# A change to a kernel

A Trainium2 kernel in Tile. Each change is traced through the code before it is run; then its result is given, and at the end why.

## The inputs

From the reference program:

~~~python
D_MODEL = 1024
BATCH = 1
SEQ = 256
DEPTH = 2
MIX_WIDTH = D_MODEL
MLA_HEADS = 8
MLA_V = (MIX_WIDTH // 2) // MLA_HEADS
MLA_NOPE = 64
MLA_ROPE = 32
MLA_Q_LORA = D_MODEL // 4
MLA_KV_LORA = D_MODEL // 8
FOX_HEADS = 8
FOX_HEAD_DIM = (MIX_WIDTH // 2) // FOX_HEADS
FOX_W = FOX_HEADS * FOX_HEAD_DIM
IN_SPLITS = (MLA_Q_LORA, MLA_KV_LORA, MLA_ROPE, FOX_W, FOX_W, FOX_W, FOX_HEADS)
IN_COLS = sum(IN_SPLITS)
Q_BLOCK = 128
ROPE_THETA = 10000.0
D_FF = D_MODEL * 7 // 2
N_EXPERTS = 8
TOP_K = 2
EPS = 1e-6
kernel_name = "hybrid_mla_fox_adaln_moe_trunk"
_drawn_inputs = setup_inputs
def setup_inputs(seed: int = 0) -> dict:
    key = jax.random.key(seed)
    ks = jax.random.split(key, 24)
    L, LD, LM = DEPTH, (DEPTH + 1) // 2, DEPTH // 2
    D, F, E = D_MODEL, D_FF, N_EXPERTS
    def nrm(k, shape, scale):
        return jax.random.normal(k, shape, jnp.float32) * scale
    def gain(k, shape):
        return 1.0 + 0.05 * jax.random.normal(k, shape, jnp.float32)
    positions = (jnp.arange(SEQ, dtype=jnp.int32)[None, :]
                 + jax.random.randint(ks[2], (BATCH, 1), 0, 1024, dtype=jnp.int32))
    return {
        "x": nrm(ks[0], (BATCH, SEQ, D), 1.0),
        "c": nrm(ks[1], (BATCH, D), 1.0),
        "positions": positions,
        "ada_w": nrm(ks[3], (L, D, 6 * D), 0.5 * D ** -0.5),
        "ada_b": nrm(ks[4], (L, 6 * D), 0.02),
        "attn_norm_g": gain(ks[5], (L, D)),
        "w_in": nrm(ks[6], (L, D, IN_COLS), D ** -0.5),
        "q_norm_g": gain(ks[7], (L, MLA_Q_LORA)),
        "w_uq": nrm(ks[8], (L, MLA_Q_LORA, MLA_HEADS * (MLA_NOPE + MLA_ROPE)), MLA_Q_LORA ** -0.5),
        "kv_norm_g": gain(ks[9], (L, MLA_KV_LORA)),
        "w_ukv": nrm(ks[10], (L, MLA_KV_LORA, MLA_HEADS * (MLA_NOPE + MLA_V)), MLA_KV_LORA ** -0.5),
        "fox_forget_b": jax.random.uniform(ks[11], (L, FOX_HEADS), jnp.float32, 1.0, 4.0),
        "mla_out_g": gain(ks[12], (L, MLA_HEADS * MLA_V)),
        "fox_out_g": gain(ks[13], (L, FOX_W)),
        "w_o": nrm(ks[14], (L, MIX_WIDTH, D), MIX_WIDTH ** -0.5),
        "ffn_norm_g": gain(ks[15], (L, D)),
        "dense_w_gate": nrm(ks[16], (LD, D, F), D ** -0.5),
        "dense_w_up": nrm(ks[17], (LD, D, F), D ** -0.5),
        "dense_w_down": nrm(ks[18], (LD, F, D), F ** -0.5),
        "router_w": nrm(ks[19], (LM, D, E), D ** -0.5),
        "moe_w_gate": nrm(ks[20], (LM, E, D, F), D ** -0.5),
        "moe_w_up": nrm(ks[21], (LM, E, D, F), D ** -0.5),
        "moe_w_down": nrm(ks[22], (LM, E, F, D), F ** -0.5),
        "final_norm_g": gain(ks[23], (D,)),
    }
def setup_inputs(seed=0):
    import zlib
    import numpy as np
    out = dict(_drawn_inputs(seed))
    spreads = {}
    factors = {'q_norm_g': 5.492, 'mla_out_g': 2.803, 'fox_out_g': 3.305}
    for name, (base, spread) in spreads.items():
        noise = np.random.default_rng([zlib.crc32(name.encode()), seed]).standard_normal(out[name].shape)
        drawn = base * np.exp(spread * noise) if base else spread * noise
        out[name] = __import__('jax').numpy.asarray(drawn.astype(out[name].dtype))
    for name, factor in factors.items():
        out[name] = (out[name] * factor).astype(out[name].dtype)
    return out
~~~

## The kernel

This version passes the check below. Parts that the changes do not touch are left out, as marked.

~~~python
import math
from collections import deque
from contextlib import ExitStack
from functools import partial
from itertools import islice
import numpy as np
import concourse.bass as bass
import concourse.tile as tile
from concourse import mybir
from concourse.bass import ds
from concourse._compat import with_exitstack
F32 = mybir.dt.float32
# ... lines 13 to 19 left out
P = 128
D = 1024
KD = D // P
S = 256
NB = S // P
H = 8
HD = 64
ROPE = 32
# ... lines 28 to 34 stand in the diff
EPS = 1e-6
MLA_SCALE = 96.0 ** -0.5
FOX_SCALE = 0.125
NEG = -1.0e30
CAP = P
# ... lines 40 to 42 left out
C_ALL = 772
RAW = 2048
RAW_BUFS = 8
SPLIT = 1024
GATES = (2, 5)
# ... lines 48 to 54 stand in the diff
AHEAD = (1, 2)
TWO_PI = 2.0 * math.pi
ROUND = 12582912.0
PI_IN = 3.1415925
def _two_pi_parts():
# ... lines 60 to 63 left out
class Stream:
    def __init__(self, nc, sources, pieces, raw_pool, split_pool, fold):
        self.nc, self.sources, self.pieces = nc, sources, pieces
        self.raw_pool, self.split_pool, self.fold = raw_pool, split_pool, fold
        self.left = [0] * len(sources)
        for u, *_ in pieces:
            self.left[u] += 1
        self.raw, self.pool_of, self.bufs = {}, {}, RAW_BUFS
        self.loaded = self.oldest = self.next_prep = 0
        self.prepped = self.given = self.released = 0
        self.ready, self.late, self.late_by = [], [], 6
        self.turns = [(split_pool, "whi", "wlo", SPLIT_BUFS)] * SPLIT_BUFS
        self.halves, self.held = [], {}
    def extend(self, raws, splits=()):
        for place in raws:
            self.pool_of[self.loaded] = place
            self.bufs += 1
            self.load()
        self.turns += splits
    def load(self, most=None):
        while self.oldest < len(self.sources) and not self.left[self.oldest]:
            self.raw.pop(self.oldest)
            self.oldest += 1
        while self.loaded < min(self.oldest + (most or self.bufs), len(self.sources)):
            src, n = self.sources[self.loaded]
            pool, tag = self.pool_of.setdefault(self.loaded, self.pool_of.get(self.loaded - self.bufs,
                                                                               (self.raw_pool, "raw")))
            t = pool.tile([P, RAW], F32, tag=tag, name=f"raw{self.loaded}")
            self.nc.sync.dma_start(t[:, :n], src)
# ... lines 93 to 101 stand in the diff
            done = self.fold(raw, *what)
            if done is not None and what[:2] in HELD:
                self.held[what[:2]] = done
            elif done is not None:
                self.late.append([done, self.late_by])
            self.used(u)
        else:
# ... lines 109 to 119 stand in the diff
        while len(self.ready) - len(self.halves) < n:
            u, raw, hi, lo = self.halves.pop(0)
            self.nc.vector.tensor_sub(lo, raw, hi.bitcast(F32))
            self.used(u)
    def used(self, u):
        self.left[u] -= 1
        self.load()
# ... lines 127 to 133 stand in the diff
            self.prep(lazy)
            n += 1
    def idle(self, most):
        self.released = self.given
        self.pump(most)
        self.settle()
    def settle(self, every=False):
        left = []
        for item in self.late:
# ... lines 143 to 145 left out
            else:
                item[1] -= 1
                left.append(item)
        self.late = left
    def get(self, n=1):
        self.settle()
        self.released = self.given
        self.pump(need=n)
        self.rest(n)
        self.given += n
        got, self.ready = self.ready[:n], self.ready[n:]
        assert len(got) == n
        return got if n > 1 else got[0]
@with_exitstack
def trunk_kernel(ctx: ExitStack, tc: tile.TileContext, x, c, positions, w_early, w_moe, router_w,
                 vecs, ada_b, final_g, consts, out):
    nc = tc.nc
    keep = ctx.enter_context(tc.tile_pool(name="keep", bufs=1))
    raw_pool = ctx.enter_context(tc.tile_pool(name="raws", bufs=RAW_BUFS))
    split_pool = ctx.enter_context(tc.tile_pool(name="splits", bufs=SPLIT_BUFS))
    tiny = ctx.enter_context(tc.tile_pool(name="tiny", bufs=2))
    row_pool = ctx.enter_context(tc.tile_pool(name="rowp", bufs=1))
    acc_pool = ctx.enter_context(tc.tile_pool(name="accs", bufs=1))
    qkv_pool = ctx.enter_context(tc.tile_pool(name="qkv", bufs=1, reuse_waits="tile"))
    gate_end = ctx.enter_context(ExitStack())
    gate_pool = gate_end.enter_context(tc.tile_pool(name="gate", bufs=1))
    psum = ctx.enter_context(tc.tile_pool(name="psum", bufs=1, space=bass.MemoryType.PSUM))
    ctx.enter_context(tc.manual_schedule())
    def scratch(shape, dtype, name):
        return tiny.tile(shape, dtype, tag="w2", name=name, bufs=4)
    def bank(tag, shape, name):
        return psum.tile(shape, F32, tag=tag, name=name, bufs={"A": 4, "B": 2, "C": 2}[tag])
    c_sb = keep.tile([P, KD], F32, name="c_sb")
    c_line = acc_pool.tile([1, D], F32, tag="acc", name="c_line")
# ... lines 180 to 204 left out
    def row(src, name, pool, at=0, n=D):
        t = pool.tile([P, n], F32, name=name)
        nc.gpsimd.dma_start(t, bass.AP(tensor=src.tensor, offset=src.offset + at, ap=[[0, P], [1, n]]))
        return t
    c_act = keep.tile([P, KD], F32, name="c_act")
    nc.scalar.activation(c_act, c_sb, AF.Silu)
    nc.scalar.activation(c_line, c_line, AF.Silu)
    fold_bank = ["B"]
    accs = {}
    def fold(w, l, section, k):
        if (l, section) == FIRST:
            ps = bank("A", [P, P], "ps_fold")
# ... lines 217 to 221 left out
        if section not in GATES:
            nc.vector.tensor_tensor_reduce(out=w, in0=w, in1=c_row, scale=1.0,
# ... lines 224 to 226 left out
        if k == 0:
            tag = "c_row" if (l, section) == HELD[-1] else "acc"
            accs[l, section] = acc_pool.tile([P, D], F32, tag=tag, name="acc")
            nc.vector.tensor_scalar(accs[l, section], w, c_act[:, k:k + 1], None, ALU.mult)
        else:
            acc = accs[l, section]
            nc.vector.scalar_tensor_tensor(acc, w, c_act[:, k:k + 1], acc, ALU.mult, ALU.add)
        if k < KD - 1:
            return None
        def done():
            def add(hf, ps):
                g = rows[l, section][:, hf * 512:hf * 512 + 512]
                nc.vector.tensor_add(g, g, ps)
            for hf in range(2):
                ps = bank(fold_bank[0], [P, 512], "ps_fold")
                nc.tensor.matmul(ps, ones, accs[l, section][:, hf * 512:hf * 512 + 512], start=True, stop=True)
                yield partial(add, hf, ps)
# ... lines 244 to 255 stand in the diff
    at = 0
    for parts in early_units():
        at += unit((w_early, at), parts)
    at = {}
    o = 0
    for e in range(E):
# ... lines 262 to 274 stand in the diff
        nc.tensor.matmul(out_, lh, rh, start=start, stop=False)
        nc.tensor.matmul(out_, lh, rl, start=False, stop=False)
        nc.tensor.matmul(out_, ll, rh, start=False, stop=stop)
    def square_sum(src, dst):
        j = scratch([P, 512], BF16, "junk")
        nc.scalar.activation(j, src, AF.Square, accum_out=dst)
    def row_r(ss, n, name, between=None):
        r = tiny.tile([P, 1], F32, name="r_" + name, bufs=4)
        part = eps
        for i in range(ss.shape[1] - 1):
            m = tiny.tile([P, 1], F32, name="rs_m", bufs=4)
            nc.vector.scalar_tensor_tensor(m, ss[:, i:i + 1], 1.0 / n, part, ALU.mult, ALU.add)
            part = m
        if between:
            between()
        nc.scalar.activation(r, ss[:, -1:], AF.Ln, scale=1.0 / n, bias=part)
# ... lines 291 to 296 left out
    def turned(src, b, dg, ps, pairs=NATURAL):
        for pair in pairs[:len(ps)]:
            for k in pair:
                nc.tensor.matmul(ps[k // 2][:, k % 2, b * P:(b + 1) * P], src[:, b, k * P:(k + 1) * P], dg,
                                 start=True, stop=True)
    def turned_x():
        ps = [bank(tag, [P, 2, S], "ps_nt") for tag in "CCBB"]
# ... lines 304 to 314 left out
    def split(hi, lo, src):
        nc.scalar.activation(hi, src, AF.Copy)
        nc.vector.tensor_sub(lo, src, hi.bitcast(F32))
    def modulated_T(l, at_g, sc, sh, ps, hi, lo):
# ... lines 319 to 321 left out
        for ks in PAIRS:
            hf = scratch([P, 2, S], F32, "hf")
            src = [(ps[k // 2][:, k % 2], a[:, k:k + 1], mod[l][:, sh * KD + k:sh * KD + k + 1]) for k in ks]
            nc.vector.tensor_scalar(hf[:, 0], *src[0], ALU.mult, ALU.add)
            nc.scalar.activation(hf[:, 1], src[1][0], AF.Identity, scale=src[1][1], bias=src[1][2])
            if rest:
                rest()
            c = slice(ks[0], ks[1] + 1, 2)
            nc.scalar.activation(hi[:, c], hf, AF.Copy)
            rest = partial(nc.vector.tensor_sub, lo[:, c], hf, hi[:, c].bitcast(F32))
        rest()
    def first_modulated_T(ps, hi, lo, steps):
        a = tiny.tile([P, KD], F32, name="a_col")
        k, rest = 0, None
        for n, bring in steps:
            bring(rest)
            c = slice(k, k + n)
# ... lines 339 to 344 left out
            nc.scalar.activation(hi[:, c], hf, AF.Copy)
            rest = partial(nc.vector.tensor_sub, lo[:, c], hf, hi[:, c].bitcast(F32))
# ... lines 347 to 349 left out
    def close(l, section, acc, parts, n, table=None, spare=None, pairs=PAIRS, early=0):
        ps = [bank(tag, [P, 2, S], "ps_nt") for tag in ("BCBC" if pairs is PAIRS else "BBCC")]
        rs, dg = [], []
        for b in range(NB):
            ss = tiny.tile([P, 2], F32, name="ss", bufs=4)
            for j in range(0 if b else early):
                for c in halves:
                    parts(j, b, c)
            for i, c in enumerate(halves):
                for j in range(0 if b else early, n):
                    parts(j, b, c)
                t = scratch([P, 512], F32, "gated")
                nc.vector.tensor_mul(t, acc[b][i], rows[l, section][:, c])
                nc.vector.tensor_add(x_sb[:, b, c], x_sb[:, b, c], t)
                square_sum(x_sb[:, b, c], ss[:, i:i + 1])
                if b and not i:
                    dg.append(diag(rs[0]))
            rs.append(row_r(ss, D, "x", ws.rest if b else None))
        dg.append(diag(rs[1]))
# ... lines 369 to 371 left out
        bank_was, fold_bank[0] = fold_bank[0], "A"
        for b in range(NB):
            turned(x_sb, b, dg[b], ps, pairs)
            for put in islice(sums, 1):
                ws.late.append([partial(tuple, (put,)), 2])
        fold_bank[0] = bank_was
        return ps, rs
    def rope_table():
        ang = scratch([P, S], F32, "ang")
        kf = scratch([P, S], F32, "kf")
        h = slice(64, P)
# ... lines 383 to 386 left out
        for part in _two_pi_parts():
            nc.vector.scalar_tensor_tensor(ang[h], kf[h], -part, ang[h], ALU.mult, ALU.add)
# ... lines 389 to 393 left out
    def column_products(hT_hi, hT_lo, ps):
        hi, lo = (x.rearrange("p (k m) -> p k m", k=KD) for x in ws.get())
        for k in range(KD):
            mm3(ps, hi[:, k], lo[:, k], hT_hi[:, k], hT_lo[:, k], k == 0, k == KD - 1)
    def first_products(hT_hi, hT_lo, pss, groups=PAIRS, late=False):
        both = [(ps, *(x.rearrange("p (k m) -> p k m", k=KD) for x in w)) for ps, w in zip(pss, ws.get(len(pss)))]
        for i, ks in enumerate(groups):
            first, last = i == 0, i == len(groups) - 1
            for ps, hi, lo in both:
                for k in ks:
# ... lines 404 to 406 left out
                    else:
                        nc.tensor.matmul(ps, lo[:, k], hT_hi[:, k], start=False, stop=False)
                if late:
                    for k in ks:
                        nc.tensor.matmul(ps, lo[:, k], hT_hi[:, k], start=False, stop=(last and k == ks[-1]))
            for ps, hi, lo in () if late else both:
                for k in ks:
                    nc.tensor.matmul(ps, hi[:, k], hT_lo[:, k], start=False, stop=(last and k == ks[-1]))
    def mixer(l, pool, ps_x, loads=None, steps=None):
# ... lines 416 to 429 left out
        ps_q = bank("A", [P, 2, S], "ps_q")
        ps_k = bank("A", [P, S], "ps_k")
        ps_g = bank("C", [P, S], "ps_g")
# ... lines 433 to 463 left out
        def norm_low_rank():
            yield
            ps_m = bank("B", [P, 2, S], "ps_m")
# ... lines 467 to 471 left out
            for m, n in enumerate((256, 128)):
# ... lines 473 to 483 left out
        aside.append(forget())
# ... lines 485 to 490 left out
        aside.append(norm_low_rank())
# ... lines 492 to 519 left out
        for kk in range(4):
            hi, lo = ws.get()
# ... lines 522 to 534 left out
        def latent():
# ... lines 536 to 540 left out
            for g in range(2):
                hi, lo = ws.get()
                hi = hi.rearrange("p (h k m) -> p h k m", h=4, k=2)
                lo = lo.rearrange("p (h k m) -> p h k m", h=4, k=2)
# ... lines 545 to 556 left out
            hi, lo = ws.get()
            hi = hi.rearrange("p (h m) -> p h m", h=H)
            lo = lo.rearrange("p (h m) -> p h m", h=H)
# ... lines 560 to 605 left out
        def group_T(g, between=None):
# ... lines 607 to 609 left out
            def high(kk, j):
                i = 4 * g + 2 * kk + j
                nc.scalar.activation(onT_hi[:, i], ps[kk][:, j], AF.Copy, scale=vec(l, V_OUT + i, 1))
# ... lines 613 to 623 left out
        acc = []
        def out_part(kd, w, b, c, start, stop):
            hi, lo = w
            t = slice(b * P, (b + 1) * P)
            mm3(acc[b][c.start // 512], onT_hi[:, kd, t], onT_lo[:, kd, t], hi[:, c], lo[:, c], start, stop)
        def out_first(kd):
            if not acc:
                acc.extend([bank("A", [P, 512], "ps_w") for _ in range(2)] for _ in range(NB))
            w = ws.get()
            for b in range(NB):
                for hf in range(2):
                    out_part(kd, w, b, halves[hf], kd == 4, False)
        n = len(heads)
        for i in range(len(AHEAD), n + 3):
# ... lines 638 to 645 left out
            if i >= 3:
# ... lines 647 to 649 left out
                if l and i == n + 2:
                    ws.extend([(qkv_pool, "v")])
            if l and i == n - 1:
                ws.extend([(qkv_pool, "q"), (qkv_pool, "k")])
# ... lines 654 to 663 left out
        last = ws.get(LAST)
        ws.settle(True)
        ws.pump(2, need=2)
        return close(l, 2, acc, lambda i, b, c: out_part(4 - LAST + i, last[i], b, c, False, i == LAST - 1), LAST,
                     "silu_and_others" if l == 0 else None, pairs=NATURAL if l else PAIRS)
    def dense(l, pool, ps_x):
# ... lines 670 to 672 left out
        acc = [[bank("A", [P, 512], "ps_d") for _ in range(2)] for _ in range(NB)]
        fold_bank[0] = "C"
        gs = {}
        def down(j, w, b, c):
            t = slice(b * P, (b + 1) * P)
            mm3(acc[b][c.start // 512], gs[j][0][:, t], gs[j][1][:, t], w[0][:, c], w[1][:, c], j == 0, j == NF - 1)
        for j in range(NF):
            if j:
                ps = bank("B", [P, 2, S], "ps_gu")
# ... lines 682 to 685 left out
            else:
                ps = bank("B", [P, S], "ps_gu"), bank("C", [P, S], "ps_gu")
                first_products(hT_hi, hT_lo, ps)
                ws.idle(4)
            if 0 < j < NF - LAST + 1:
                w = ws.get()
                for b in range(NB):
                    for hf in range(2):
                        down(j - 1, w, b, halves[hf])
# ... lines 695 to 698 left out
            nc.scalar.activation(s, ps[0], AF.Silu)
# ... lines 700 to 704 left out
        last = ws.get(LAST)
        ws.settle(True)
        ws.pump(1, need=2)
        nc.scalar.preload_act_table_set("natural_log_exp_and_others")
        fold_bank[0] = "B"
        return close(l, 5, acc, lambda i, b, c: down(NF - LAST + i, last[i], b, c), LAST, spare=(1, 2), early=LAST - 1)
    def experts(l, outer, ps_x, rs):
# ... lines 712 to 716 left out
        for dst, src in ((ident16, ident), (tri16, tri), (ones16, ones)):
            nc.gpsimd.tensor_copy(dst, src)
# ... lines 719 to 724 left out
        def pick(e):
            pk = outer.tile([P, NB, CAP], BF16, name="pick")
# ... lines 727 to 730 left out
            ps = bank("B", [P, S], "ps_b")
# ... lines 732 to 734 left out
            nc.scalar.activation(bt, ps, AF.Copy)
            back[e] = bt
            yield pk
        with tc.tile_pool(name="route", bufs=1, reuse_waits="tile") as pool:
            hT = pool.tile([P, KD, S], F32, name="rT")
            rest = [pool.tile([P, D], F32, name="rest", bufs=2) for _ in range(NB)]
            nc.scalar.activation(xn[0][:, 0], x_sb[:, 0], AF.Copy, scale=rs[0])
# ... lines 742 to 748 left out
            nc.scalar.activation(xn[0][:, 1], x_sb[:, 1], AF.Copy, scale=rs[1])
            for b in range(NB):
                nc.vector.scalar_tensor_tensor(rest[b], x_sb[:, b], rs[b], xn[0][:, b], ALU.mult,
                                               ALU.subtract)
                nc.scalar.activation(xn[1][:, b], rest[b], AF.Copy)
            ps = bank("A", [P, NB, P], "ps_r")
# ... lines 755 to 780 left out
            ps_p = bank("A", [P, 3, E], "ps_p")
# ... lines 782 to 795 left out
                of = outer.tile([P, 2, NB, E], F32, name="of")
# ... lines 797 to 807 left out
        with tc.tile_pool(name="moe", bufs=1, reuse_waits="tile") as pool:
            def gather(e, pk):
                for k0 in range(0, KD, 2):
                    hi = pool.tile([P, 2, CAP], F32R, name=f"xe_hi{k0}")
                    lo = pool.tile([P, 2, CAP], F32R, name=f"xe_lo{k0}")
                    ps = bank("B", [P, 2, CAP], "ps_g")
                    for j in range(2):
                        n = 0
                        for part in xn:
                            for b in range(NB):
                                nc.tensor.matmul(ps[:, j], part[:, b, (k0 + j) * P:(k0 + j + 1) * P],
                                                 pk[:, b], start=(n == 0), stop=(n == 5))
                                n += 1
                    hf = scratch([P, 2, CAP], F32, "hf")
                    for j in range(2):
                        k = k0 + j
                        nc.scalar.activation(hf[:, j], ps[:, j], AF.Identity, scale=a[:, k:k + 1],
                                             bias=shift_col(k))
                    split(hi, lo, hf)
                    xe[e] += [(hi[:, j], lo[:, j]) for j in range(2)]
                    yield
# ... lines 829 to 841 stand in the diff
                job = jobs.popleft() if jobs else None
                if job is not None:
                    job()
            def turn(pend):
                e, ch, act = pend
# ... lines 847 to 857 stand in the diff
                    for i in range(n):
                        nc.tensor.transpose(ps[:, i], act[:, (f0 + i) * P:(f0 + i + 1) * P], ident)
                    split(hi[:, :n], lo[:, :n], ps)
                    g += [(hi[:, i], lo[:, i]) for i in range(n)]
                    yield
            def down(pend):
                e, ch, g = pend
                if ch == 0:
                    y_ps[e] = [bank("C", [P, 512], "ps_y") for _ in range(2)]
                for f in range(NFC):
                    hi, lo = ws.get()
                    g_hi, g_lo = g[f]
                    last = ch == CH - 1 and f == NFC - 1
                    steps = [(hf, lh, w) for lh, w in ((g_hi, hi), (g_hi, lo), (g_lo, hi)) for hf in range(2)]
                    if last:
                        steps.sort(key=lambda s: s[0])
                    for hf, lh, w in steps:
                        nc.tensor.matmul(y_ps[e][hf], lh, w[:, hf * 512:(hf + 1) * 512],
                                         start=(ch == 0 and f == 0 and lh is g_hi and w is hi),
                                         stop=(last and lh is g_lo))
                    yield f
                    step()
            def finish(e):
# ... lines 881 to 885 left out
                def high(hf):
                    y[hf].append(scratch([P, 512], F32R, "y_hi"))
                    nc.scalar.activation(y[hf][1], y[hf][0], AF.Copy)
                def low(hf):
                    y[hf].append(scratch([P, 512], F32R, "y_lo"))
                    nc.vector.tensor_sub(y[hf][2], y[hf][0], y[hf][1].bitcast(F32))
                def scatter(b, hf):
                    ps = bank("B", [P, 512], "ps_sc")
                    t = slice(b * P, (b + 1) * P)
# ... lines 895 to 897 left out
                    nc.vector.scalar_tensor_tensor(xs, ps, gates[:, b, e:e + 1], xs, ALU.mult, ALU.add)
                steps = [[partial(f, hf) for f in (gated, high, low)] +
                         [partial(scatter, b, hf) for b in range(NB)] for hf in range(2)]
                (g0, h0, l0, *s0), (g1, h1, l1, *s1) = steps
                return [job for part in ((g0, h0), (l0, g1), s0[:1], s0[1:], (h1,), (l1,), s1[:1], s1[1:])
# ... lines 903 to 909 stand in the diff
                    nc.vector.tensor_mul(ts[hf], y_ps[e][hf], rows[l, 5][:, c])
                rs = []
                for b in range(NB):
                    ss = tiny.tile([P, 2], F32, name="ss", bufs=4)
                    for hf, c in enumerate(halves):
                        ps = bank("A", [P, 512], "ps_sc")
# ... lines 916 to 919 left out
                    rs.append(row_r(ss, D, "x"))
                for b in range(NB):
                    for c in halves:
# ... lines 923 to 925 left out
            pend = None
            ahead = gather(0, pk)
            next(ahead)
            next(ahead)
            next(picked)
# ... lines 931 to 937 stand in the diff
                        elif k == 5 and pend is not None:
# ... lines 939 to 965 stand in the diff
                        new = next(turned_)
                        product()
                        product()
                    for f in down(pend) if pend is not None else ():
                        if f >= 2:
# ... lines 971 to 977 stand in the diff
                    if ch == CH - 2 and e + 1 < E:
                        pk = next(picked)
                    pend = new
                while jobs:
                    step()
            for _ in turned_:
                pass
            fg = raw_pool.tile([P, RAW], F32, tag="raw", name="fg")[:, :D]
            nc.sync.dma_start(fg, bass.AP(tensor=final_g.tensor, offset=final_g.offset, ap=[[0, P], [1, D]]))
            for _ in down(pend):
                pass
            return last_rows(E - 1, fg)
    def overflow(l, hT, posm, gating, gates, most, late):
        n = nc.values_load(most[0:1, 0:1], min_val=0, max_val=S)
        with tc.If(n > CAP):
            gating()
            more = scratch([P, NB, E], F32, "more")
            nc.vector.scalar_tensor_tensor(more, posm, float(CAP), gates, ALU.is_ge, ALU.mult)
            wall = w_moe.rearrange("(e n) -> e n", e=E)
            def rows_of(e, o, n_):
                return wall[ds(e, 1), o:o + P * n_].rearrange("a (p n) -> p (a n)", p=P)
            with tc.For_i(0, E, 1) as e:
                acc = [[bank("A", [P, 512], "ps_oa") for _ in range(2)] for _ in range(NB)]
# ... lines 1001 to 1011 stand in the diff
                        ps = bank("B", [P, 2, S], "ps_og")
# ... lines 1013 to 1019 stand in the diff
                        s = scratch([P, S], F32, "osilu")
                        nc.scalar.activation(s, ps[:, 0], AF.Silu)
                        nc.vector.tensor_mul(s, s, ps[:, 1])
                        w = acc_pool.tile([P, D], F32, tag="c_row", name="od")
                        nc.sync.dma_start(w, src["d", f])
                        for hf in range(2):
                            for b in range(NB):
                                nc.tensor.matmul(acc[b][hf], s[:, b * P:(b + 1) * P],
                                                 w[:, hf * 512:(hf + 1) * 512],
                                                 start=(ch == 0 and f == 0),
                                                 stop=(ch == CH - 1 and f == NFC - 1))
                for b in range(NB):
                    for hf in range(2):
                        t = scratch([P, 512], F32, "ogated")
                        nc.vector.tensor_add(t, late[hf], rows[l, 5][:, hf * 512:hf * 512 + 512])
                        nc.vector.tensor_mul(t, acc[b][hf], t)
# ... lines 1036 to 1038 left out
    def gate_row(l, section):
        pool = gate_pool if section == 2 else row_pool
        rows[l, section] = pool.tile([P, D], F32, tag=f"gate{section}", name=f"gate{section}_{l}")
# ... lines 1042 to 1048 left out
    c_row = acc_pool.tile([P, D], F32, name="c_row")
# ... lines 1050 to 1054 left out
    for hf in range(2):
        ps = bank("A", [P, 512], "ps_c")
        c = slice(hf * 512, hf * 512 + 512)
        nc.tensor.matmul(ps, every, c_line[:, c], start=True, stop=True)
        nc.scalar.activation(c_row[:, c], ps, AF.Copy)
# ... lines 1060 to 1077 left out
    with tc.tile_pool(name="mix0", bufs=1, reuse_waits="tile") as pool:
        ps_x, _ = mixer(0, pool, ps_x, more_loads, steps)
    gate_row(1, 2)
    with tc.tile_pool(name="ffn0", bufs=1, reuse_waits="tile") as pool:
        ps_x, _ = dense(0, pool, ps_x)
    gate_row(1, 5)
    with tc.tile_pool(name="mix1", bufs=1, reuse_waits="tile") as pool:
# ... lines 1085 to 1095 stand in the diff
        out.append(x)
        upto = (i + 1) * len(folds) // len(pieces)
        out += folds[n:upto]
        n = upto
    return out
def ada(l, *sections):
    return [("ada", l, s, k) for s in sections for k in range(KD)]
def early_order():
    order = [("ada", 0, s, k) for k in range(KD) for s in (1, 0)]
    order[14:] = [("ada", 0, 0, KD - 1), ("in", 0, 0, 0), ("ada", 0, 1, KD - 1)]
    order.insert(10, ("in", 0, 0, 3))
    for l in range(DEPTH):
        into = [("in", l, u, m) for u, m in [(0, 3)] + [(u, m) for u in range(4) for m in range(3 + (u > 0))]]
        into = [y for y in into if y not in order]
        low = [("uq", l, 0), ("uq", l, 1), ("ukv", l)]
        wo = [("wo", l, k) for k in (4, 5, 6, 7, 0, 1, 2, 3)]
        if l == 0:
            order += into[:2] + woven(into[2:], ada(0, 4) + ada(0, 3)[:2]) + low + ada(0, 2) + wo[:4] + ada(0, 3)[2:] + wo[4:]
            ffn = []
            for j in range(NF):
                ffn += [("dg", j), ("du", j)]
                if 0 < j < NF - LAST + 1:
                    ffn.append(("dd", j - 1))
            order += woven(ffn, ada(0, 5) + ada(1, 2, 4, 1, 0, 3))
            order += [("dd", NF - LAST + i) for i in range(LAST)]
        else:
            order += into[:4] + woven(into[4:], ada(1, 5)) + low + wo
    return order
def early_units():
    units, half = [], {}
    alone = (("ukv", 0), ("ukv", 1), ("in", 0, 0, 3), ("in", 0, 0, 0), ("ada", 0, 0, KD - 1), ("ada", 0, 1, KD - 1))
    for x in early_order():
        kind = x[0] == "ada"
        if x in alone:
            units.append([x])
        elif kind in half:
            half.pop(kind).append(x)
        else:
            units.append([x])
# ... lines 1135 to 1148 stand in the diff
def lay_out(inputs):
    f = {k: np.asarray(v) for k, v in inputs.items()}
    def stationary(w):
        k, n = w.shape
        return w.reshape(k // P, P, n // P, P).transpose(2, 1, 0, 3)
# ... lines 1154 to 1156 left out
    part = {}
    for l in range(DEPTH):
        a = f["ada_w"][l].reshape(P, KD, 6, D)
        for _, _, s, k in ada(l, *range(6)):
            part["ada", l, s, k] = (a[:, k, s] if s in GATES else
# ... lines 1162 to 1166 left out
        for u, x in enumerate((np.concatenate([w[:, :384], misc], 1), w[:, 416:928], w[:, 928:1440])):
            for m, y in enumerate(stationary(x)):
                part["in", l, u, m] = y
        x = moving(w[:, 1440:1952])
        for m in range(4):
            part["in", l, 3, m] = x[2 * m:2 * m + 2].transpose(1, 0, 2)
        x = f["w_uq"][l].reshape(256, H, 96)
        x = np.concatenate([x, x[:, :, 80:96], x[:, :, 64:80]], 2).reshape(2, P, H, P).transpose(1, 2, 0, 3)
        for g in range(2):
            part["uq", l, g] = x[:, 4 * g:4 * g + 4]
        part["ukv", l] = f["w_ukv"][l]
        for k, y in enumerate(moving(f["w_o"][l])):
            part["wo", l, k] = y
    for name, x in (("dg", stationary(f["dense_w_gate"][0])), ("du", stationary(f["dense_w_up"][0])),
                    ("dd", moving(f["dense_w_down"][0]))):
        for j, y in enumerate(x):
            part[name, j] = y
    for e in range(E):
# ... lines 1185 to 1192 stand in the diff
        return np.concatenate([np.concatenate([part[x].reshape(P, -1) for x in u], 1).reshape(-1)
                               for u in units])
    w_early = joined(early_units())
    w_moe = joined([u for e in range(E) for ch in range(CH) for u in moe_units(e, ch)])
    def col(a):
# ... lines 1198 to 1225 left out
def kernel(**inputs):
# ... lines 1227 to 1231 left out
    for name, a in lay_out(inputs).items():
        a = np.ascontiguousarray(a)
        arrays[f"in_{name}_dram"] = a
        args.append(nc.dram_tensor(f"in_{name}_dram", a.shape, mybir.dt.from_np(a.dtype),
                                   kind="ExternalInput").ap())
    args.append(nc.dram_tensor("out_0_dram", (S, D), F32, kind="ExternalOutput").ap())
# ... lines 1238 to 1241 left out
~~~

## The check

Each version is built for the chip and then run in the instruction-level simulator with its race detector on. The run must end, and the outputs must be finite and agree with the reference within bounds. A version can fail by a data race, a semaphore race, a deadlock, NaN or inf, wrong values, a read of memory that it has not written, or a refusal by the build. The simulator fills memory that was never written with NaN and refuses most reads of bytes that still belong to an earlier tile. Tile gives a tile its slot at its first write; tiles of one tag take their slots in the order in which the code first writes them, while other ready work may be reordered; a deadlock over slots is found when the kernel is built.

## Change 1, to the kernel above

~~~diff
--- before.py
+++ after.py
@@ -28,7 +28,7 @@
 FF = 3584
 NF = FF // P
 E = 8
-CH = 4
+CH = 7
 FC = FF // CH
 NFC = FC // P
 DEPTH = 2
@@ -48,7 +48,7 @@
 FIRST = (0, 0)
 HELD = ((1, 2), (1, 5))
 SPLIT_BUFS = 4
-MORE_BUFS = 2
+MORE_BUFS = 1
 LAST = 2
 NATURAL = ((0, 1), (2, 3), (4, 5), (6, 7))
 PAIRS = ((0, 2), (1, 3), (4, 6), (5, 7))
@@ -93,9 +93,9 @@
             self.raw[self.loaded] = t
             self.loaded += 1
     def prep(self, lazy=False):
-        u, o, n, what = self.pieces[self.next_prep]
+        u, o, what = self.pieces[self.next_prep]
         self.load()
-        raw = self.raw[u][:, o:o + n]
+        raw = self.raw[u][:, o:o + SPLIT]
         i = self.next_prep
         self.next_prep += 1
         if what is not None:
@@ -109,11 +109,11 @@
             self.turns.append(self.turns.pop(0))
             pool, *tags, bufs = self.turns[-1]
             hi, lo = (pool.tile([P, SPLIT], F32R, tag=tag, name=f"w{i}", bufs=bufs) for tag in tags)
-            self.nc.scalar.activation(hi[:, :n], raw, AF.Copy)
+            self.nc.scalar.activation(hi, raw, AF.Copy)
             if not lazy:
                 self.rest(len(self.ready))
-            self.ready.append((hi[:, :n], lo[:, :n]))
-            self.halves.append((u, raw, hi[:, :n], lo[:, :n]))
+            self.ready.append((hi, lo))
+            self.halves.append((u, raw, hi, lo))
             self.prepped += 1
     def rest(self, n=None):
         n = len(self.ready) if n is None else n
@@ -127,7 +127,7 @@
     def pump(self, most=None, need=0, lazy=False):
         n = 0
         while self.next_prep < len(self.pieces) and (most is None or n < most):
-            if self.pieces[self.next_prep][3] is None:
+            if self.pieces[self.next_prep][2] is None:
                 ahead = len(self.turns) - (self.prepped >= self.given + need)
                 if self.prepped >= self.released + ahead:
                     break
@@ -244,12 +244,10 @@
         return done
     sources, pieces = [], []
     def unit(src, parts):
-        n = sum(size_of(y) for y in parts)
+        n = SPLIT * len(parts)
         sources.append((bass.AP(tensor=src[0].tensor, offset=src[0].offset + src[1], ap=[[n, P], [1, n]]), n))
-        o = 0
-        for y in parts:
-            place[y] = (len(sources) - 1, o)
-            o += size_of(y)
+        for i, y in enumerate(parts):
+            place[y] = (len(sources) - 1, i * SPLIT)
         return P * n
     place = {}
     order = early_order()
@@ -262,13 +260,13 @@
         for ch in range(CH):
             for parts in moe_units(e, ch):
                 at[parts[0]] = (w_moe, o, parts)
-                o += P * sum(size_of(y) for y in parts)
+                o += P * SPLIT * len(parts)
     for y in moe_order():
         if y in at:
             unit(at[y][:2], at[y][2])
         order.append(y)
     for y in order:
-        pieces.append((*place[y], size_of(y), y[1:] if y[0] == "ada" else None))
+        pieces.append((*place[y], y[1:] if y[0] == "ada" else None))
     ws = Stream(nc, sources, pieces, raw_pool, split_pool, fold)
     halves = (slice(0, 512), slice(512, 1024))
     def mm3(out_, lh, ll, rh, rl, start, stop):
@@ -829,13 +827,12 @@
             def wide(e, ps):
                 for k in range(KD):
                     xe_hi, xe_lo = xe[e][k]
-                    hi, lo = ws.get()
-                    n = FC // 2
+                    c = halves[k % 2]
+                    if k % 2 == 0:
+                        hi, lo = ws.get()
                     for lh, w in ((xe_hi, hi), (xe_hi, lo), (xe_lo, hi)):
-                        for hf in range(2):
-                            nc.tensor.matmul(ps[hf][:, :n], lh, w[:, hf * n:(hf + 1) * n],
-                                             start=(k == 0 and lh is xe_hi and w is hi),
-                                             stop=(k == KD - 1 and lh is xe_lo))
+                        nc.tensor.matmul(ps, lh, w[:, c], start=(k == 0 and lh is xe_hi and w is hi),
+                                         stop=(k == KD - 1 and lh is xe_lo))
                     yield k
             y_ps, jobs = {}, deque()
             def step():
@@ -847,11 +844,10 @@
                 g = []
                 yield e, ch, g
                 if (e, ch) == (E - 1, CH - 1):
-                    groups = [(f, min(f + 2, NFC), [pool.tile([P, 2, CAP], F32R, name=f"xe_{w}{f}")
-                                                    for w in ("hi", "lo")]) for f in range(0, NFC, 2)]
+                    groups = [(f, f + 2, [pool.tile([P, 2, CAP], F32R, name=f"xe_{w}{f}")
+                                          for w in ("hi", "lo")]) for f in range(0, NFC, 2)]
                 else:
-                    whole = [pool.tile([P, NFC, CAP], F32R, name=f"g_{w}") for w in ("hi", "lo")]
-                    groups = [(f, min(f + 4, NFC), [t[:, f:min(f + 4, NFC)] for t in whole]) for f in (0, 4)]
+                    groups = [(0, NFC, [pool.tile([P, NFC, CAP], F32R, name=f"g_{w}") for w in ("hi", "lo")])]
                 for f0, f1, (hi, lo) in groups:
                     n = f1 - f0
                     ps = bank("B", [P, n, P], "ps_gt")
@@ -903,7 +899,6 @@
                         for job in (*part, None)]
             def last_rows(e, fg):
                 o = out.rearrange("(b p) d -> p b d", p=P)
-                halves = [slice(i * 512, i * 512 + 512) for i in range(2)]
                 bt = back.pop(e)
                 ts = [scratch([P, 512], F32, "yt") for _ in range(2)]
                 for hf, c in enumerate(halves):
@@ -931,7 +926,7 @@
             jobs += [None] * 4 + puts + [gating]
             for e in range(E):
                 for ch in range(CH):
-                    pg = [bank("A", [P, 512], "ps_gate") for _ in range(2)]
+                    pg = bank("A", [P, FC], "ps_gate")
                     for k in wide(e, pg):
                         if (e, ch) == (0, 0) and k % 2:
                             next(ahead, None)
@@ -939,27 +934,25 @@
                             pend, *_ = turn(pend)
                         else:
                             step()
-                    n = FC // 2
                     act = pool.tile([P, FC], F32, name="act")
-                    for hf in range(2):
-                        nc.scalar.activation(act[:, hf * n:(hf + 1) * n], pg[hf][:, :n], AF.Silu)
+                    nc.scalar.activation(act, pg, AF.Silu)
                     if ch == CH - 2 and e + 1 < E:
                         picked = pick(e + 1)
                         next(picked)
                     if (e, ch) == (E - 1, CH - 1):
                         nc.scalar.preload_act_table_set("natural_log_exp_and_others")
-                    pu = [bank("A", [P, 512], "ps_up") for _ in range(2)]
+                    pu = bank("A", [P, FC], "ps_up")
                     ahead = gather(e + 1, pk) if ch == CH - 1 and e + 1 < E else iter(())
                     for k in wide(e, pu):
                         if k % 2:
                             next(ahead, None)
                         else:
                             step()
-                    halves = deque((act[:, hf * n:(hf + 1) * n], pu[hf][:, :n]) for hf in range(2))
+                    parts = deque(slice(c, c + FC // 2) for c in (0, FC // 2))
                     def product():
-                        if halves:
-                            h, up = halves.popleft()
-                            nc.vector.tensor_mul(h, h, up)
+                        if parts:
+                            c = parts.popleft()
+                            nc.vector.tensor_mul(act[:, c], act[:, c], pu[:, c])
                     new, turned_ = (e, ch, act), iter(())
                     if (e, ch) == (E - 1, CH - 1):
                         turned_ = turn(new)
@@ -971,7 +964,7 @@
                             next(turned_, None)
                         if f % 2:
                             product()
-                    while halves:
+                    while parts:
                         product()
                     if ch == 0 and e:
                         jobs.extend(finish(e - 1))
@@ -1001,11 +994,9 @@
                 for ch in range(CH):
                     src, o = {}, ch * MOE_CHUNK
                     for parts in moe_units(0, ch):
-                        n_ = sum(size_of(y) for y in parts)
-                        i = 0
-                        for y in parts:
-                            src[y[0], y[3]] = rows_of(e, o, n_)[:, i:i + size_of(y)]
-                            i += size_of(y)
+                        n_ = SPLIT * len(parts)
+                        for i, y in enumerate(parts):
+                            src[y[0], y[3]] = rows_of(e, o, n_)[:, i * SPLIT:(i + 1) * SPLIT]
                         o += P * n_
                     for f in range(NFC):
                         c = slice(f * P, (f + 1) * P)
@@ -1013,7 +1004,7 @@
                         for i, g in enumerate("gu"):
                             w = acc_pool.tile([P, KD, P], F32, tag=("c_row", "acc")[i], name=f"o{g}")
                             for k in range(KD):
-                                nc.sync.dma_start(w[:, k], src[g, k][:, c])
+                                nc.sync.dma_start(w[:, k], src[g, k // 2][:, halves[k % 2]][:, c])
                             for k in range(KD):
                                 nc.tensor.matmul(ps[:, i], w[:, k], hT[:, k], start=(k == 0),
                                                  stop=(k == KD - 1))
@@ -1085,11 +1076,11 @@
         ps_x, rs = mixer(1, pool, ps_x)
     gate_end.close()
     more_raws = ctx.enter_context(tc.tile_pool(name="raws2", bufs=MORE_BUFS, reuse_waits="tile"))
+    ms = ctx.enter_context(tc.tile_pool(name="ms", bufs=1, reuse_waits="tile"))
+    ws.turns.insert(0, (ms, "s1", "s2", 1))
     ws.extend([(more_raws, "raw")] * MORE_BUFS, [(acc_pool, "c_row", "acc", 1)])
     with tc.tile_pool(name="ffn1", bufs=1, reuse_waits="tile") as outer:
         experts(1, outer, ps_x, rs)
-def size_of(piece):
-    return FC if piece[0] in ("g", "u") else 1024
 def woven(pieces, folds):
     out, n = [], 0
     for i, x in enumerate(pieces):
@@ -1135,14 +1126,14 @@
             half[kind] = units[-1]
     return units
 def moe_units(e, ch):
-    g, u = ([(w, e, ch, k) for k in range(KD)] for w in "gu")
+    g, u = ([(w, e, ch, k) for k in range(KD // 2)] for w in "gu")
     d = [("d", e, ch, f) for f in range(NFC)]
     return [w[i:i + 2] for w in (g, u, d) for i in range(0, len(w), 2)]
 def moe_order():
     order, prev = [], []
     for e in range(E):
         for ch in range(CH):
-            order += [(w, e, ch, k) for w in "gu" for k in range(KD)] + prev
+            order += [(w, e, ch, k) for w in "gu" for k in range(KD // 2)] + prev
             prev = [("d", e, ch, f) for f in range(NFC)]
     return order + prev
 MOE_CHUNK = P * (2 * KD * FC + NFC * D)
@@ -1185,8 +1176,8 @@
         for name, x in (("g", f["moe_w_gate"]), ("u", f["moe_w_up"])):
             x = moving(x[0, e])
             for ch in range(CH):
-                for k in range(KD):
-                    part[name, e, ch, k] = x[k, :, ch * FC:(ch + 1) * FC]
+                for k in range(KD // 2):
+                    part[name, e, ch, k] = x[2 * k:2 * k + 2, :, ch * FC:(ch + 1) * FC].transpose(1, 0, 2)
         for j, y in enumerate(moving(f["moe_w_down"][0, e])):
             part["d", e, j // NFC, j % NFC] = y
     def joined(units):
~~~

### Trace

1. The hunks, in order.
   - `CH` 4→7 makes FC 512 and NFC 4.
   - `MORE_BUFS` 2→1 removes one 8 KiB raw slot.
   - `Stream.prep` and `pump`: pieces lose their size and become `(u, o, what)`. Every piece is SPLIT = 1024 wide, and whole `hi`, `lo` tiles are handed out.
   - `unit`, the offset table and `pieces` use SPLIT.
   - `wide`: one get per two k, and one PSUM bank in place of two.
   - `turn`: one group of 4, or two groups of 2 at the end.
   - `last_rows` loses its local `halves`; `pg`, `pu` and `act` become 512 wide; `halves` becomes `parts`.
   - `overflow`: new slicing of `src`.
   - New pool `ms` with tags s1 and s2, inserted at the front of `ws.turns`; `size_of` is removed.
   - `moe_units`, `moe_order` and `lay_out`: gate and up pieces now hold two k each.

2. Are all pieces really 1024 columns? The removed `size_of` gave FC only to "g" and "u", and 1024 to the rest. A gate piece is now `x[2 * k:2 * k + 2, :, ch * FC:(ch + 1) * FC].transpose(1, 0, 2)`, which is (P, 2, 512), or 1024 per partition. `pieces` holds `what` at index 2 and `pump` tests `[2]`; `prep` unpacks three. A unit of two parts is 2048 = RAW, and single early units are 1024. All agree.

3. DRAM offsets. A chunk has 2 + 2 + 2 units of 2048 columns, so 12288·P. `MOE_CHUNK` is P·(2·8·512 + 4·1024) = 12288·P, the same. `at` advances by `P * SPLIT * len(parts)`, matching `joined`. `part["d", e, j // NFC, j % NFC]` with 28 rows gives 7 chunks of 4.

4. Order of pieces against gets. `moe_order` gives 4 g, 4 u, then the previous chunk's 4 d. The code takes 4 gets in `wide(e, pg)`, 4 in `wide(e, pu)`, then 4 in `down(pend)`. At (0,0) `prev` is empty and `pend` is None. The last 4 d come from the closing `down(pend)`. Matched.

5. `wide` by hand. At k=0 it gets w0 and uses `halves[0]`, which is k-tile 0. At k=1 it uses `halves[1]` of the same pair, k-tile 1. At k=6 it gets the fourth piece, and k=7 takes its second half. `start` is true only at k=0 for (xe_hi, hi), and `stop` at k=7 for xe_lo. Output is 512 fp32, one 2 KiB bank, which is what the Trainium skill's PSUM page allows one matmul. The pair stays live over a yield: can its slot be declared free meanwhile? `released = given` is set in `get` and `idle`, among others; between the two halves runs only `step`, and its printed lines call neither. The next get follows both halves.

6. Which `halves` does `wide` see? The old deque made `halves` local to `experts`. It is now `parts`, so the name resolves to `halves = (slice(0, 512), slice(512, 1024))` in the kernel body. `last_rows` and `overflow` take the same slices. `product` takes `parts.popleft()`, a slice, and multiplies `act[:, c]` by `pu[:, c]`: one PSUM input, legal on VectorE.

7. Inserting a turn at the front: can a prep take a slot whose reader is issued later, which could deadlock? The turns become ms, four splits, acc: length 6. Let q0 be the first piece after the insertion. q0 takes ms, and q1 takes the slot of q0−4 = q1−5. `pump` goes on only while `prepped < released + ahead`, with ahead 5 once `prepped >= given + need`. So q1 needs released ≥ q1−4, and piece q1−5 is already released. q2 to q4 are the same. q5 takes acc, and q6 returns to ms, six pieces back. In the other case ahead is 6, but then `prepped < given + need`, and inside `get` released equals given, so the distance is below need. The ring is safe.

8. After the last mixer, `ws.get(LAST)` and `ws.pump(2, need=2)` fill four slots: two wo pieces and two gate pieces. With no get before the experts' loop, at most ms and two splits follow even if released catches up. Thus acc (q5) is not yet occupied by the stream during the routing phase, where `overflow`'s hT lives; its "c_row" and "acc" tiles stay available.

9. Raw ring. `extend` gives the next source the new slot, raises `bufs` by one, and later sources use `loaded - self.bufs`. One extra slot rather than two leaves the same arithmetic. `used` runs after the `tensor_sub` has been issued, so a reload never precedes its readers. `fg` comes when at most two sources remain, against eight slots.

10. Space. One raw fewer is −8 KiB; s1 and s2 are 1024·4 bytes each, +8 KiB. `act` falls from 3584 to 2048 bytes and the two `g_` tiles from 3584 to 2048 each. The total does not grow. `ms` is opened after `gate_end.close()` with `reuse_waits="tile"`, so it waits on earlier occupants, whose readers were issued before.

11. `turn`. A middle chunk has four transposes into `[P, 4, P]`, exactly one B bank, split into `g_hi`/`g_lo`. It runs at k=5, before the new `act` is written and after the previous `down` read g. On the last chunk, `next(turned_)` returns g, both products run, then f=2 makes group 0 and f=3 group 1 in `xe_*0` and `xe_*2`. `wide(7, pu)` has finished reading those. g holds 4 entries before the closing `down`.

12. Job timing, since `down` has fewer steps. `finish(e-1)` is queued at the end of (e, 0): 18 entries. Chunk 1 takes 7 steps in gate and 4 in up before its `down` allocates new C banks. Both reads of `y_ps[e-1]` (g0 first, g1 fifth) come by then. The rest end early in chunk 2, before `pick` at chunk 5 and `gather` at chunk 6, so scratch "w2" is not squeezed.

13. `gather(e + 1)` at odd k: at k=1 it rewrites `xe_hi0`, holding tiles 0 and 1, both already used by issued matmuls. On (0,0), k=1 makes tiles 4 and 5, and k=3 makes 6 and 7, before k=4 needs them. `pk` is renewed at the end of chunk 5.

14. `overflow`: `src[g, k // 2][:, halves[k % 2]][:, c]` picks k-tile k and columns f·128 below 512. This matches the layout of step 2.

15. Whole tiles now reach `x.rearrange(...)`. Tiles already take `.bitcast` directly in `split(hi, lo, hf)`, and slices of them take the rest, so this looks legal, though no printed line calls rearrange on a bare tile. No other printed caller of `size_of` remains.

16. Forecast: the version should pass. The riskiest new access is the first reuse of split slots behind the inserted ms turn; `if self.prepped >= self.released + ahead` closes it. The remaining doubt lies in left-out lines.

Verdict before the run: it passes the check (chance of passing: 84 in 100).

### Result

The version passed the check.

## Why change 1 passed

A near version deadlocked:

~~~text
DeadlockException: Deadlock detected!
Tile raw133_6840 (needed by I-6841, InstDMACopy from kernel.py::92) is waiting for a slot of tag 'raw' of pool 'raws' (bufs=8); all of that tag's slots are held by raw121_4620, raw122_4674, raw123_4794, raw124_4939, raw127_5173, raw129_5233, raw130_5285, raw131_5352.
Tile w238_6767 (needed by I-6769, InstActivation from kernel.py::112) is waiting for a slot of tag 'whi' of pool 'splits' (bufs=4); all of that tag's slots are held by w234_5281, w235_5287, w236_5458, w237_6764.
[cut]
~~~

From that version to this one (the hunks that bear on the fault; 19 others are left out):

~~~diff
--- before.py
+++ after.py
@@ -128,5 +128,5 @@
         n = 0
         while self.next_prep < len(self.pieces) and (most is None or n < most):
-            if self.pieces[self.next_prep][3] is None:
+            if self.pieces[self.next_prep][2] is None:
                 ahead = len(self.turns) - (self.prepped >= self.given + need)
                 if self.prepped >= self.released + ahead:
@@ -1087,9 +1078,8 @@
     more_raws = ctx.enter_context(tc.tile_pool(name="raws2", bufs=MORE_BUFS, reuse_waits="tile"))
     ms = ctx.enter_context(tc.tile_pool(name="ms", bufs=1, reuse_waits="tile"))
-    ws.extend([(more_raws, "raw")] * MORE_BUFS, [(acc_pool, "c_row", "acc", 1), (ms, "s1", "s2", 1)])
+    ws.turns.insert(0, (ms, "s1", "s2", 1))
+    ws.extend([(more_raws, "raw")] * MORE_BUFS, [(acc_pool, "c_row", "acc", 1)])
     with tc.tile_pool(name="ffn1", bufs=1, reuse_waits="tile") as outer:
         experts(1, outer, ps_x, rs)
-def size_of(piece):
-    return FC if piece[0] in ("g", "u") else 1024
 def woven(pieces, folds):
     out, n = [], 0
~~~

The weak place is where the slot ring grows while four split slots are in use. `early_order` yields 234 pieces, so w234 is the first gate piece. 96 of the 234 are folds, so 138 pieces were prepped. After `ws.get(LAST)` and `ws.pump(2, need=2)`, given is 138 and prepped is 140.

By the experts' first `get`, released is 138. With six turns, `ahead` is 5 and `pump` goes on while prepped is below 143, so it reaches w238. That limit is a count. It is sound only if the slot next in turn is empty or belongs to an already released piece.

The near version put both new turns at the end. Thus w236 to w238 drew split slots: those of w232, w233 and then w234. But w234 is the piece the experts' first `get` is to hand out, and its matmuls are issued after w238's copy. The message shows that: w238 waits for `whi`, held by w234 to w237. The raw133 wait is likely a consequence.

`ws.turns.insert(0, (ms, "s1", "s2", 1))` gives w236 the empty slot, w237 that of w232 and w238 that of w233. The kernel before the change had one extra turn: `ahead` 4, so w238 was not prepped then. The rule comes from the code and the message.

The trace in hindsight. The forecast was right. Step 7 decided it: it ran the inserted ring piece by piece and found q1's slot, that of q1−5, already released. The same sum condemns the near version, where a piece takes the slot four back while only five back is sure to be released.



Step 8 rests on left-out lines of `experts` for "With no get before the experts' loop"; step 5 speaks only for printed lines, and jobs such as `puts` and `gating` are not shown. Step 15's doubt, `rearrange` on a bare tile, is settled for the build and the simulator, as is the space sum of step 10. Whether the `If(n > CAP)` branch of step 14 ran is not shown. No chip run is given.

To carry over. When slots are added to a rotating ring that is already full, check by piece number whose slot each next piece takes, and whether the look-ahead limit guarantees that piece was released; here two slots appended at the end let one piece run too far, and one placed at the front did not.
